# A change to a kernel

A Trainium2 kernel in raw Bass. Each change is traced through the code before it is run; then its result is given, and at the end why.

## The inputs

From the reference program:

~~~python
D_MODEL = 1024
BATCH = 1
SEQ = 256
DEPTH = 2
N_MIXERS = 4
N_META = 16
Q_BLOCK = 128
EPS = 1e-6
POOL_WINDOWS = (2, 4, 8, 16)
N_POOL_GROUPS = len(POOL_WINDOWS)
POOL_GROUP = D_MODEL // N_POOL_GROUPS
N_HEADS = 16
HEAD_DIM = D_MODEL // N_HEADS
MLA_HEADS = 16
MLA_Q_RANK = 384
MLA_KV_RANK = 256
MLA_NOPE = 64
MLA_ROPE = 32
MLA_V = 64
ROPE_THETA = 10000.0
D_FF = ((-(-8 * D_MODEL // 3) + 255) // 256) * 256
DEPTH_2 = 1
GRID_W = 64
CTX_LEN = 256
HEAD_DIM_2 = 64
NA_HEADS = 8
NA_WIDTH = NA_HEADS * HEAD_DIM_2
NA_WIN_H = 8
NA_WIN_W = 16
HY_WIDTH = D_MODEL // 2
HY_ORDER = 2
HY_SHORT = 3
HY_EMB = 33
HY_BANDS = (HY_EMB - 1) // 2
HY_FFN = 64
HY_FAST_DECAY = 0.3
HY_SLOW_DECAY = 1.5
HY_TARGET = 1e-2
HY_FILTER_SCALE = 0.008
HY_PROJ = (HY_ORDER + 1) * HY_WIDTH
FFN_HIDDEN = -(-(8 * D_MODEL) // (3 * 256)) * 256
N_MOD = 6
RMS_EPS = 1e-6
NEG_INF = -1e30
IN_WIDTH = 3 * NA_WIDTH + HY_PROJ + 2 * D_MODEL
_drawn_inputs = setup_inputs
def setup_inputs(seed=0):
    out = dict(first_inputs(seed))
    for name, value in second_inputs(seed + 1).items():
        if name != "x":
            out[name + "_2"] = value
    return out
def setup_inputs(seed=0):
    import zlib
    import numpy as np
    out = dict(_drawn_inputs(seed))
    spreads = {}
    factors = {'norm_mix': 2.685,
     'norm_ffn': 3.273,
     'pool_scale': 3.194,
     'final_norm': 2.719,
     'norm1_g_2': 8.0,
     'norm2_g_2': 31.6,
     'na_rpb_2': 64.0,
     'hy_conv_b_2': 8.0,
     'hy_sin_freq_2': 8.0,
     'final_g_2': 7.871}
    for name, (base, spread) in spreads.items():
        noise = np.random.default_rng([zlib.crc32(name.encode()), seed]).standard_normal(out[name].shape)
        drawn = base * np.exp(spread * noise) if base else spread * noise
        out[name] = __import__('jax').numpy.asarray(drawn.astype(out[name].dtype))
    for name, factor in factors.items():
        out[name] = (out[name] * factor).astype(out[name].dtype)
    return out
~~~

## The kernel

This version passes the check below. Parts that the changes do not touch are left out, as marked.

~~~python
import math
from contextlib import ExitStack
import numpy as np
from concourse import mybir
from concourse.alu_op_type import AluOpType as ALU
F32 = mybir.dt.float32
F32R = mybir.dt.float32r
ACT = mybir.ActivationFunctionType
D = 1024
KT = 8
T0 = 272
T1 = 256
# ... lines 13 to 26 left out
ROWS = ((16, 128), (0, 16), (144, 128))
# ... lines 28 to 31 left out
def constants():
    c = np.zeros((128, NCONST), np.float32)
    c[:, C_ID:C_ID + 128] = np.eye(128)
    c[:, C_ONE:C_ONE + 128] = 1.0 / D
# ... lines 36 to 38 left out
    for g, w in enumerate(WINDOWS):
# ... lines 40 to 90 left out
def weight_tiles(T):
# ... lines 92 to 95 left out
    def ffn(i, first, gate_up, down):
        rows = {m: first + k for k, m in enumerate(gate_up)}
        rows_dn = {e: first + len(gate_up) + k for k, e in enumerate(down)}
# ... lines 99 to 129 left out
    slot, before, had = [], [], {}
# ... lines 131 to 140 left out
def build(nc, T):
# ... lines 142 to 144 left out
    psum = ctx.enter_context(nc.psum_tensor("psum", [128, 8, 512], F32))
    spans, mem, memr = [], [], []
    def place(tensors, off, n, p0, p1):
        k = max(i for i, s in enumerate(spans) if s <= off)
        assert off + n <= (spans + [WORDS])[k + 1]
        return tensors[k][p0:p1, off - spans[k]:off - spans[k] + n]
    def f(off, n, p0=0, p1=128):
        return place(mem, off, n, p0, p1)
    def r(off, n, p0=0, p1=128):
        return place(memr, off, n, p0, p1)
# ... lines 155 to 174 left out
    GC, GA2, G2N = (top.take(8) for _ in range(3))
    SCR = top.at
    spans += [RAW, HI, H, SCR]
    for tensors, name, dtype in ((memr, "memr", F32R), (mem, "mem", F32)):
        with ExitStack() as held:
            for k, s0 in enumerate(spans):
# ... lines 181 to 185 left out
    HTOK = st.take(3 * D)
    XH, XL = st.take(3 * D), st.take(3 * D)
    NALL = NBAND + 4 * T0 + 4 * 16
    BAND, BH = st.take(NALL), st.take(NALL)
    BL = BH + NBAND + 4 * T0
# ... lines 191 to 203 left out
    FTMP = [[[fa[i].take(FN[i]) for _ in range(4)] for _ in range(2)] for i in range(3)]
    FCOL = [fa[2].take(2) for _ in range(2)]
    sb = Area(SCR, FFN_LIMIT)
    QH, QL = [sb.take(256) for _ in range(2)], [sb.take(256) for _ in range(2)]
    KH, KL = [sb.take(T0) for _ in range(2)], [sb.take(T0) for _ in range(2)]
    TQ, TK, TV = sb.take(256), sb.take(T0), [sb.take(T0) for _ in range(2)]
    VH, VL, VM = ([sb.take(256) for _ in range(2)], [sb.take(256) for _ in range(2)], [sb.take(128) for _ in range(2)])
    Z1 = 192
    ZN = Z1 + T0
    BETA, KEEP, LATER, ATT = ([sb.take(ZN + 1) for _ in range(2)] for _ in range(4))
# ... lines 214 to 216 left out
    CTX, RC, CU = ex.take(8 * T1), ex.take(T1), [ex.take(T1) for _ in range(2)]
    SQA2, SQT2 = ex.take(T1), [ex.take(T1) for _ in range(2)]
# ... lines 219 to 225 left out
    KCH, KCL, KXH, KXL = (z5.take(4 * T1) for _ in range(4))
    QN, QR = ([z5.take(T1) for _ in range(2)] for _ in range(2))
    NB, NMASK = [z5.take(768) for _ in range(2)], z5.take(384)
    z5.at = max(z5.at, FREE_SC + 7 * 1024)
    FREE_AV = z5.at
    VCH, VCL, VXH, VXL = (z5.take(2 * 512) for _ in range(4))
    PX = [z5.take(512) for _ in range(4)]
    TMP = [z5.take(T1) for _ in range(4)] + [RSTD]
# ... lines 234 to 261 left out
    def pb(b, n=512, p0=0, p1=128, at=0):
        return psum[p0:p1, b, at:at + n]
# ... lines 264 to 274 left out
    htok_in = [sem(f"htok_in{i}") for i in range(3)]
# ... lines 276 to 281 left out
    band_mm, p_hi, p_lo, pool_mm, h_new = sems("band_mm p_hi p_lo pool_mm h_new")
# ... lines 283 to 298 left out
    nb_zero, nb_done, ns_mm, ns_least, ns_exp, ns_norm, nt_mm, pt_hi, pt_lo, na_mm, yn_hi, yn_lo, gate_act = sems(
        "nb_zero nb_done ns_mm ns_least ns_exp ns_norm nt_mm pt_hi pt_lo na_mm yn_hi yn_lo gate_act")
    table_hi, table_lo, fl_mm, fl_dve, pm_hi, sp_mm, ks_done = sems(
        "table_hi table_lo fl_mm fl_dve pm_hi sp_mm ks_done")
    dt_mm, dt_dve, y_hi, back_mm, back_dve, back_hi = sems(
        "dt_mm dt_dve y_hi back_mm back_dve back_hi")
    ma_mm, mg_dve, mg_pool, m_hi, m_lo, sh_dve, sh_act, sh_lo = sems(
        "ma_mm mg_dve mg_pool m_hi m_lo sh_dve sh_act sh_lo")
    gain_act, end_mm, end_act, end_dve, end_out = sems("gain_act end_mm end_act end_dve end_out")
    tiles, entries = weight_tiles(T)
    slot, before = slots()
    entry_of = {x: e for e, (kind, x) in enumerate(entries) if kind == "tile"}
    kv_order = {W_KV + j: k for k, j in enumerate(range(8))}
    freed, taken = [], []
    n = 0
    for d in range(W_END):
        if d in kv_order:
            freed.append((kv_freed, kv_order[d] + 1))
        else:
            n += 1
            freed.append((w_freed, n))
    n_ada = 0
    for kind, x in entries:
        if kind == "ada":
            n_ada += 1
            taken.append((ada_done, n_ada))
        else:
            taken.append((w_lo_pool, x + 1) if x < POOL_LO else (w_lo, x + 1 - POOL_LO))
    low = {x: taken[e] for x, e in entry_of.items()}
    def raw(e):
        return f(RAW + (e % NRAW) * SLOT, tiles[entries[e][1]][1] if entries[e][0] == "tile" else SLOT)
    def w_of(d):
        return HI + slot[d] * SLOT, LO + slot[d] * SLOT
    def mix_w(step):
        return W_MIX + MIX_TILES.index(step)
    bank_of = {}
    def tensor(pe):
        owner, held, at = [None] * 8, set(), [0]
        def bank(key, evicted, value):
            b = at[0]
            while b in held:
                b = (b + 1) % 8
            at[0] = (b + 1) % 8
            if owner[b]:
                pe.wait_ge(*owner[b])
            owner[b] = (evicted, value)
            bank_of[key] = b
            return b
        def mm(out, a, b, start, stop):
            return pe.matmul(out, a, b, start=start, stop=stop)
        def mm3(out, wh, wl, xh, xl, start, stop):
            mm(out, wh, xh, start, False)
            mm(out, wh, xl, False, False)
            return mm(out, wl, xh, False, stop)
        def heads(out, qh, ql, kh, kl, n):
            for k, (a, b) in enumerate(((qh, kh), (qh, kl), (ql, kh))):
                for h in range(2):
                    p0, p1 = 64 * h, 64 * h + 64
                    last = mm(out(h), r(a, 128, p0, p1), r(b, n, p0, p1), k == 0, k == 2)
            return last
        def tr(out, in_, p=128):
            return pe.transpose(out, in_, ident[0:p, 0:p])
        def weights(d):
            pe.wait_ge(*low[d])
            return w_of(d)
        def product(out, d, xh, xl, kts=range(KT), at=0):
            wh, wl = w_of(d)
            for kt in kts:
                last = mm3(out, r(wh + 128 * (kt - at), 128), r(wl + 128 * (kt - at), 128), xh(kt), xl(kt), kt == 0, kt == KT - 1)
            return last
        def mean_square(root, s, n):
            b = bank(("ms", root), root_done, root)
            pe.wait_ge(cst_in, 16)
            pe.wait_ge(sq_add, 6 * (s + 1))
            mm(pb(b, n), ones, f(SQA, n), True, False)
            pe.wait_ge(sq_act, 8 * (s + 1))
            mm(pb(b, n), ones, f(SQT[1], n), False, True).then_inc(ms_mm, 1)
        def pooled(i):
            g = i // 2
            pe.wait_ge(x_lo, (3, 6, 9, 9)[g])
            b = bank(("p", i), p_lo, i + 1)
            def x(half, src, n):
                return r(half + D * src + 128 * i, 128, 0, n)
            fb = r(BH + NBAND + T0 * g, T0, 0, 16)
            mm(pb(b, T0), x(XH, 1, 16), fb, True, False)
            mm(pb(b, T0), x(XL, 1, 16), fb, False, False)
            mm(pb(b, 16), x(XH, 1, 16), r(BL + 16 * g, 16, 0, 16), False, False)
            for src, at, n in ((0, 16, 144), (2, 144, 128)):
# ... lines 387 to 393 stand in the diff
            pe.wait_ge(p_lo, 2 * g + 2)
            for m in range(2):
                b = bank(("pm", 2 * g + m), h_new, 2 * g + m + 1)
                for k in range(2):
                    o = 256 * k + 128 * m
                    last = mm3(pb(b, T0), r(wh + o, 128), r(wl + o, 128), a_hi(2 * g + k), a_lo(2 * g + k), k == 0, k == 1)
                last.then_inc((pool_mm, w_freed)[m], 1)
        pe.wait_ge(pre_pool, 1)
        at[0] = 1
        for k in range(NWARM):
            mm(pb(0), f(WARM, 128), f(WARM, 512), True, True)
        pe.wait_ge(pre_pool, 3)
        for i in range(4):
            pooled(i)
        pool_mix(0)
        pooled(4)
        pooled(5)
        pool_mix(1)
        pooled(6)
        pooled(7)
        pool_mix(2)
        pool_mix(3)
        def gate_up(i, m, s=None):
            d, n = W_FFN[i] + 2 * m, FNA[i]
            pairs = (("g", d, gate_ev), ("u", d + 1, up_ev))
            def xh(kt):
                return a_hi(kt, 0, n)
            def xl(kt):
                return a_lo(kt, 0, n)
            if s is None:
                for key, t, ev in pairs:
                    weights(t)
                    b = bank((key, i, m), ev, NF * i + m + 1)
                    product(pb(b, n), t, xh, xl).then_inc(w_freed, 1)
                return
            for kt in range(KT):
                for key, t, ev in pairs:
                    if kt == 0:
                        weights(t)
                        bank((key, i, m), ev, NF * i + m + 1)
                    pe.wait_ge(n_lo, KT * s + kt + 1)
                    last = product(pb(bank_of[key, i, m], n), t, xh, xl, [kt])
                    if kt == KT - 1:
                        last.then_inc(w_freed, 1)
        def down(i, stage):
            n = FN[i]
            for m in range(KT):
                b = bank(("d", i, m), h_new, KT * stage + m + 1)
                kt = 0
                for c, cnt in enumerate((8, 7, 7)):
                    wh, wl = weights(W_FFN[i] + 2 * NF + 3 * m + c)
                    for j in range(cnt):
                        if m == 0:
                            pe.wait_ge(hid_lo, NF * i + kt + 1)
                        last = mm3(pb(b, n), r(wh + 128 * j, 128), r(wl + 128 * j, 128), r(HH[i] + kt * n, n),
                                   r(HL[i] + kt * n, n), kt == 0, kt == NF - 1)
                        kt += 1
                    last.then_inc(w_freed, 1)
        gate_up(0, 0, 0)
        gate_up(0, 1)
        mean_square(1, 0, T0)
        for m in range(2, NF):
            gate_up(0, m)
        down(0, 1)
        def qkv(p, s=None):
            parts = (("q", q_ev, NMETA, T1), ("k", k_ev, 0, T0), ("v", v_ev, 0, T0))
            for kts in ([range(KT)] if s is None else [[kt] for kt in range(KT)]):
                for a, (key, ev, n0, n) in enumerate(parts):
                    d = W_SB + 3 * p + a
                    if kts[0] == 0:
                        weights(d)
                        bank((key, p), ev, p + 1)
                    if s is not None:
                        pe.wait_ge(n_lo, KT * s + kts[0] + 1)
                    last = product(pb(bank_of[key, p], n), d, lambda kt: a_hi(kt, n0, n), lambda kt: a_lo(kt, n0, n), kts)
                    if kts[-1] == KT - 1:
                        last.then_inc(w_freed, 1)
        def v_turn(p):
            k = p % 2
            b = bank(("vt", p), vt_lo, 2 * p + 2)
            pe.wait_ge(v_ev, p + 1)
# ... lines 475 to 492 left out
        def attend(p):
# ... lines 494 to 500 left out
            mm(pb(b), r(VM[k], 128), r(AM, 512), False, True).then_inc(av_mm, 1)
# ... lines 502 to 543 left out
        def filter_layer(n, w, x, k):
            b = bank(("fil", n), fil_dve, 7 * n + 1)
            mm(pb(b, T1, 0, 64), f(w, 64, 0, k), f(x, T1, 0, k), True, True).then_inc(fil_mm, 1)
# ... lines 547 to 549 left out
        for m in range(2, NF):
            gate_up(1, m)
            if m == 13:
# ... lines 553 to 555 left out
                mm(pb(b, T1), ones, f(SQA, T1), True, False)
                mm(pb(b, T1), ones, f(SQT[1], T1), False, True).then_inc(ms_mm, 1)
# ... lines 558 to 590 left out
        for i in range(KT):
            gemm(W_KV + i, ("cx", i), kc_lo if i < 4 else v_cp, i % 4 + 1, ctx_hi, ctx_lo, (c_lo, 1)).then_inc(cx_mm, 1)
            if i == 0:
# ... lines 594 to 596 left out
                mm(pb(b1, T1), ones, f(SQA, T1), True, False)
                mm(pb(b1, T1), ones, f(SQT[1], T1), False, True).then_inc(fin_mm, 1)
                pe.wait_ge(sq2_add, 6)
                pe.wait_ge(sq2_act, 8)
                mm(pb(b2, T1), ones, f(SQA2, T1), True, False)
                mm(pb(b2, T1), ones, f(SQT2[1], T1), False, True).then_inc(fin_mm, 1)
# ... lines 603 to 642 left out
        def filter_tile(n):
            for t in range(2):
                for d in range(2):
                    b = bank(("fl", n, t, d), fl_dve, 13 * n + 7 * t + d + 1)
                    o = W3S + 1024 * d + 512 * n
                    mm(pb(b), r(HID2 + 128 * t, 128), r(o, 512), True, False)
                    mm(pb(b), r(HID2 + T1 + 128 * t, 128), r(o, 512), False, True).then_inc(fl_mm, 1)
# ... lines 650 to 797 left out
        for q in range(2):
            mm(pb(b, 1, at=q), f(SQA + 128 * q, 128), ones[:, 0:1], True, False)
            last = mm(pb(b, 1, at=q), f(SQT[1] + 128 * q, 128), ones[:, 0:1], False, True)
        last.then_inc(end_mm, 1)
        b = bank("end2", end_out, 5)
        for q in range(2):
            pe.wait_ge(end_dve, q + 2)
            last = mm(pb(b, 128, at=128 * q), ones, f(DIAG + 128 * q, 128), True, True)
        last.then_inc(end_mm, 1)
    def vector(dve):
# ... lines 808 to 840 left out
        for i in range(2):
            n = ROWS[i][1]
            row = f(HTOK + D * i, D, 0, n)
            dve.wait_ge(htok_in[i], 16)
            dve.tensor_tensor_reduce(out=f(XL + D * i, D, 0, n), in0=row, in1=row, scale=1.0 / D, scalar=0.0,
# ... lines 846 to 848 left out
        def scaled_low(c):
            for i in range(3):
                o, w, n = D * i + XCOLS[c][0], XCOLS[c][1], ROWS[i][1]
                dve.wait_ge(x_hi, 3 * c + i + 1)
                dve.scalar_tensor_tensor(r(XL + o, w, 0, n), f(HTOK + o, w, 0, n), f(SS + 6 + i, 1, 0, n),
# ... lines 854 to 896 left out
        def ffn(i, root, after, hook=None):
# ... lines 898 to 1039 left out
        def filter_layer(n, bias):
# ... lines 1041 to 1048 left out
            for j, c in enumerate((PI_HI, PI_MID, PI_LO)):
# ... lines 1050 to 1271 left out
        def filter_tile(n):
            c = 13 * n
            for t in range(2):
# ... lines 1275 to 1291 left out
                for i, x in enumerate((pl, hb)):
# ... lines 1293 to 1296 left out
        def transform(n):
            for ft in range(2):
# ... lines 1299 to 1313 left out
                for i, x in enumerate((t1, t3)):
# ... lines 1315 to 1338 left out
            dve.tensor_tensor(z, pb(bank_of["bt", t]), f(X1T + 512 * t, 512), ALU.mult).then_inc(back_dve, 1)
            dve.wait_ge(back_hi, t + 1)
            minus(r(UL + 512 * t, 512), z, rf(UH + 512 * t, 512)).then_inc(back_dve, 1)
        used(27)
        transform(1)
        used(31)
        dve.wait_ge(conv_done, 24)
        for j in range(4):
            z = f(SPARE[j % 2] + T1 * (j // 2), T1)
            dve.wait_ge(back_mm, j + 3)
            dve.tensor_tensor(z, pb(bank_of["bf", j], T1), f(X2 + T1 * j, T1), ALU.mult).then_inc(back_dve, 1)
            dve.wait_ge(back_hi, j + 3)
            minus(r(YHYL + T1 * j, T1), z, rf(YHYH + T1 * j, T1)).then_inc(back_dve, 1)
        used(32)
        def merged_low(i):
            dve.wait_ge(m_hi, i + 1)
            minus(r(ML + T1 * i, T1), f(MRG[i % 2][0], T1), rf(MH + T1 * i, T1)).then_inc(m_lo, 1)
        for i in range(KT):
            t1, t2 = (f(o, T1) for o in MRG[i % 2])
            dve.wait_ge(ma_mm, i + 1)
            dve.wait_ge(gate_act, 9 + i)
            if i > 1:
                dve.wait_ge(m_lo, i - 1)
            dve.tensor_tensor(t1, pb(bank_of["ma", i], T1), f(GATE[i], T1), ALU.mult).then_inc(mg_dve, 1)
            dve.wait_ge(*freed[W_MIXO + i])
            dve.tensor_tensor(t2, pb(bank_of["mb", i], T1), f(GATE[8 + i], T1), ALU.mult).then_inc(mg_dve, 1)
            if i:
                merged_low(i - 1)
            used(33 + i)
        merged_low(KT - 1)
        for o in (AH, AL):
            dve.memset(rf(o, KT * T0).rearrange("p (k t) -> p k t", k=KT)[:, :, T1:T1 + 2], 0.0).then_inc(sh_dve, 1)
        dve.wait_ge(sh_act, 1)
        minus(column(r, AL), f(MOD + 24, 8).rearrange("p (k t) -> p k t", t=1), column(rf, AH)).then_inc(sh_lo, 1)
        for m in range(KT):
            dve.wait_ge(*freed[W_OUT + m])
            dve.scalar_tensor_tensor(hx(m, NMETA, T1), pb(bank_of["out", m], T1), f(MOD + 16 + m, 1), hx(m, NMETA, T1),
                                     ALU.mult, ALU.add).then_inc(h_new, 1)
            if m:
                norm_low(3, m - 1, f(G2N + m - 1, 1), NMETA, T1)
                add_square(5, m - 1, T1)
            if m == KT - 1:
                norm_low(3, m, f(G2N + m, 1), NMETA, T1)
            if m != KT - 2:
                low_halves((W_OUT + 7, W_OUT + 10, W_OUT + 11, W_FFN[2] + 6)[m // 2])
        def after_last(m, product):
            dve.scalar_tensor_tensor(hx(m, NMETA, T1), product, f(MOD + 40 + m, 1), hx(m, NMETA, T1),
                                     ALU.mult, ALU.add).then_inc(h_new, 1)
            if m:
                add_square(6, m - 1, T1)
        ffn(2, 5, after_last)
        dve.wait_ge(end_act, 1)
        dve.reciprocal(f(TOK, 2), f(TOK, 2)).then_inc(end_dve, 1)
        dve.wait_ge(end_dve, 1)
        for q in range(2):
            dve.tensor_scalar(f(DIAG + 128 * q, 128), ident, f(TOK + q, 1), float(D), ALU.mult, ALU.mult).then_inc(end_dve, 1)
        dve.wait_ge(end_mm, 2)
        for i, n in OUTS:
            each = f(HG + T1 * i, n * T1).rearrange("p (k t) -> p k t", k=n)
            scale = pb(bank_of["end2"], T1).rearrange("p (o t) -> p o t", o=1).broadcast_to((128, n, T1))
            dve.wait_ge(gain_act, i + n)
            dve.tensor_tensor(each, each, scale, ALU.mult).then_inc(end_out, 1)
    def scalar(act):
        place = [0]
        def high_halves(end):
            while place[0] < min(end, W_END):
                d = place[0]
                e, n, (oh, ol) = entry_of[d], tiles[d][1], w_of(d)
                place[0] += 1
                act.wait_ge(raw_in[e % NRAW], 16 * (e // NRAW + 1))
                if before[d] is not None:
                    act.wait_ge(*freed[before[d]])
                if W_FFN[2] <= d < W_FFN[2] + NSPLIT - LENT:
                    act.wait_ge(m_lo, KT)
                act.activation(r(oh, n), raw(e), ACT.Copy).then_inc(w_hi, 1)
        def square(s, i, x, n):
            if i == 0 and s:
                act.wait_ge(*((ms_mm, s) if s < 5 else (fin_mm, 2) if s == 5 else (ms_mm, 5)))
            if i > 2:
                act.wait_ge(sq_add, 6 * s + i - 2)
# ... lines 1419 to 1424 stand in the diff
        act.wait_ge(htok_in[2], 16)
        act.activation(f(XL + 2 * D, D, 0, n), f(HTOK + 2 * D, D, 0, n), ACT.Square, bias=0.0, scale=D ** -0.5,
                       accum_out=f(SS + 2, 1, 0, n)).then_inc(pre_act, 1)
        act.wait_ge(pre_dve, 3)
        act.wait_ge(pre_act, 1)
        act.activation(f(SS + 3, 3), f(SS, 3), ACT.Sqrt, bias=epsc).then_inc(pre_act, 1)
        act.wait_ge(pre_dve, 4)
        def scaled_high(c):
            for i in range(3):
                o, w, n = D * i + XCOLS[c][0], XCOLS[c][1], ROWS[i][1]
                copy(r(XH + o, w, 0, n), f(HTOK + o, w, 0, n), f(SS + 6 + i, 1, 0, n)).then_inc(x_hi, 1)
        def pooled_high(i):
            act.wait_ge(band_mm, i + 1)
            copy(a_hi(i), pb(bank_of["p", i], T0), vec("norm_mix0", i)).then_inc(p_hi, 1)
        def norm_high(s, h, i, gain, n0, n):
            act.wait_ge(h_new, KT * h + i + 1)
            copy(a_hi(i, 0, n), hx(i, n0, n), gain).then_inc(n_hi, 1)
        def pool_norm(g):
            act.wait_ge(*freed[W_POOL + g])
            for j in (2 * g, 2 * g + 1):
                norm_high(0, 0, j, vec("norm_ffn0", j), 0, T0)
        scaled_high(0)
        high_halves(1)
        scaled_high(1)
        high_halves(2)
        act.wait_ge(vec_in, 16)
        pooled_high(0)
        pooled_high(1)
        scaled_high(2)
        high_halves(4)
        pooled_high(2)
        pooled_high(3)
        high_halves(5)
        pooled_high(4)
        pooled_high(5)
        pool_norm(0)
        high_halves(6)
        pooled_high(6)
        pooled_high(7)
        pool_norm(1)
        pool_norm(2)
        pool_norm(3)
        high_halves(W_FFN[0] + 4)
        for j in range(KT):
            square(0, j, hx(j), T0)
        high_halves(W_FFN[0] + 6)
        def ffn(i, root, after, hook=None):
            n, base, shift = FN[i], W_FFN[i], i == 2
            for m in range(NF):
                k, c = m % 2, NF * i + m + 1
                TT, SSL, UU, GG = FTMP[i][k]
                if m == 0:
                    high_halves(base + 10)
                    act.wait_ge(ms_mm, root)
                    act.activation(f(SROOT, n), pb(bank_of["ms", root], n), ACT.Sqrt, bias=epsc).then_inc(root_done, 1)
                if i == 0 and m == 2:
                    act.wait_ge(c_in, 16)
                    act.activation(f(SILC, 2048), f(SILC, 2048), ACT.Silu).then_inc(silc_done, 1)
                act.wait_ge(gate_ev, c)
                if m >= 2:
                    act.wait_ge(prod_done, c - 2)
                act.activation(f(SSL, n), f(TT, n), ACT.Silu, bias=f(FCOL[k], 1) if shift else 0.0).then_inc(silu_done, 1)
                if 0 < m < NF - 1:
                    high_halves(base + 2 * (m + 1) + 6)
                act.wait_ge(prod_done, c)
                copy(r(HH[i] + m * n, n), f(GG, n)).then_inc(hid_hi, 1)
                if hook:
                    hook(m)
            high_halves(base + 2 * NF + 6)
            for m in range(KT):
                d = base + 2 * NF + 3 * m
                high_halves(d + 7)
                after(m)
                if hook or m != KT - 2:
                    high_halves(d + 9)
        def after_ffn0(m):
            norm_high(1, 1, m, vec("norm_mix1", m), 0, T0)
            square(1, m, hx(m), T0)
        ffn(0, 1, after_ffn0)
        def qk_high(p):
# ... lines 1505 to 1820 left out
        used(27)
        transform(1)
        for m in range(11, 15):
            gate(m)
            used(17 + m)
        for j in range(4):
            act.wait_ge(back_dve, 2 * j + 5)
            copy(r(YHYH + T1 * j, T1), f(SPARE[j % 2] + T1 * (j // 2), T1)).then_inc(back_hi, 1)
        gate(15)
        used(32)
        def merged_high(i):
            act.wait_ge(mg_pool, i + 1)
            copy(r(MH + T1 * i, T1), f(MRG[i % 2][0], T1)).then_inc(m_hi, 1)
        for i in range(KT):
            if i:
                merged_high(i - 1)
            used(33 + i)
        merged_high(KT - 1)
        act.wait_ge(sh_dve, 2)
        copy(column(r, AH), f(MOD + 24, 8).rearrange("p (k t) -> p k t", t=1)).then_inc(sh_act, 1)
        for m in range(KT):
            norm_high(3, 4, m, f(G2N + m, 1), NMETA, T1)
            square(5, m, hx(m, NMETA, T1), T1)
            if m != KT - 2:
                high_halves((W_OUT + 7, W_OUT + 10, W_OUT + 11, W_FFN[2] + 6)[m // 2])
        def after_last(m):
            act.wait_ge(h_new, 5 * KT + m + 1)
            if m == KT - 2:
                act.activation(f(SROOT, 1), epsc, ACT.Sqrt)
            square(6, m, hx(m, NMETA, T1), T1)
            copy(f(HG + T1 * m, T1), hx(m, NMETA, T1), vec("final_g", m)).then_inc(gain_act, 1)
        ffn(2, 5, after_last)
        act.wait_ge(end_mm, 1)
        act.activation(f(TOK, 2), pb(bank_of["end1"], 2), ACT.Sqrt, bias=epsc).then_inc(end_act, 1)
    def gpsimd(pool):
        pool.memset(f(WARM, 512), 0.0).then_inc(pre_pool, 1)
        pool.wait_ge(first_in, 32)
        pool.tensor_copy(r(BH + NBAND, NALL - NBAND, 0, 16), f(BAND + NBAND, NALL - NBAND, 0, 16)).then_inc(pre_pool, 1)
        pool.wait_ge(band_in, 16)
        pool.tensor_copy(r(BH, NBAND), f(BAND, NBAND)).then_inc(pre_pool, 1)
        for d in range(POOL_LO):
            n, (oh, ol) = tiles[d][1], w_of(d)
            pool.wait_ge(w_hi, d + 1)
            pool.tensor_tensor(r(ol, n), raw(entry_of[d]), rf(oh, n), ALU.subtract).then_inc(w_lo_pool, 1)
        pool.wait_ge(h_new, 2 * KT)
        for o in VM:
            pool.memset(rf(o, 128), 0.0).then_inc(sb_clear, 1)
        pool.memset(rf(AM, 512), 0.0).then_inc(sb_clear, 1)
        for o in KEEP:
            pool.memset(f(o + ZN, 1), 1.0).then_inc(sb_clear, 1)
        for p in range(8):
            for h in range(2):
                pool.wait_ge(sig_done, 4 * p + 2 * h + 2)
                if p:
                    pool.wait_ge(turn_mm, p)
                for x, (c, n) in enumerate(((0, 144), (Z1, T0))):
                    pool.wait_ge(scan_done, 4 * p + 2 * h + x + 1)
                    pool.tensor_tensor(f(ATT[h] + c, n), f(BETA[h] + c, n), f(LATER[h] + c, n), ALU.mult).then_inc(att_done, 1)
        pool.wait_ge(h_new, 4 * KT)
        pool.wait_ge(c_lo, KT)
        for o in NB:
            pool.memset(f(o + 384, 384), 0.0).then_inc(nb_zero, 1)
        for h in range(8):
            if h == 0:
                pool.wait_ge(tables_in, 32)
            pool.wait_ge(nb_in[h % 2], 16 * (h // 2 + 1))
            pool.tensor_tensor(f(NB[h % 2], 384), f(NB[h % 2], 384), f(NMASK, 384), ALU.add).then_inc(nb_done, 1)
        for i in range(KT):
            t1, t2 = (f(o, T1) for o in MRG[i % 2])
            pool.wait_ge(mg_dve, 2 * i + 2)
            pool.tensor_tensor(t1, t1, t2, ALU.add).then_inc(mg_pool, 1)
    def sync(sp):
        place = [0]
        def raws(end):
            while place[0] <= entry_of[min(end, W_END) - 1]:
                e = place[0]
                kind, x = entries[e]
                place[0] += 1
                if e >= NRAW:
                    sp.wait_ge(*taken[e - NRAW])
# ... lines 1901 to 1907 stand in the diff
        sp.dma_start(f(BAND, NBAND), T["band"]).then_inc(band_in, 16)
        raws(1)
        sp.dma_start(f(VEC, NVEC), T["vecs"]).then_inc(vec_in, 16)
        raws(4)
        sp.dma_start(f(H, KT * T0), T["ht"]).then_inc(h_in, 16)
        raws(6)
        sp.dma_start(f(CST, NCONST), T["cst"]).then_inc(cst_in, 16)
        raws(9)
        sp.dma_start(f(SILC, 2048), T["c2"].partition_broadcast(128)).then_inc(c_in, 16)
        raws(W_FFN[1] + 16)
        sp.wait_ge(*freed[W_SBO + 7])
        sp.dma_start(f(CTX, 8 * T1), T["ctx"]).then_inc(ctx_in, 16)
        sp.dma_start(f(FZ, T1, 0, 33), T["hy_z"]).then_inc(fz_in, 16)
        sp.dma_start(f(FW1, 64, 0, 33), T["hy_w1"]).then_inc(fz_in, 16)
        sp.dma_start(f(FW2, 64, 0, 64), T["hy_w2"]).then_inc(fz_in, 16)
        raws(W_MIX + 4)
        sp.wait_ge(h_new, 4 * KT)
        sp.wait_ge(c_lo, KT)
        sp.dma_start(f(ROPE, 2 * T1), T["rope"]).then_inc(tables_in, 16)
        sp.dma_start(f(NMASK, 384), T["na_mask"]).then_inc(tables_in, 16)
        sp.wait_ge(nb_zero, 2)
        bias(0)
        bias(1)
        for p, end in enumerate((14, 19, 20)):
            raws(W_MIX + end)
            sp.wait_ge(ns_least, 4 * p + 4)
            bias(2 * p + 2)
            bias(2 * p + 3)
        raws(W_MIX + 23)
        sp.wait_ge(ns_mm, 8)
        sp.wait_ge(ns_least, 16)
        sp.dma_start(f(W3R, 2048, 0, 64), T["hy_w3"]).then_inc(w3_in, 16)
        sp.dma_start(f(MATR, 1024), T["dft_k"]).then_inc(dft_in, 16)
        raws(W_MIX + 24)
        sp.wait_ge(nt_mm, 16)
        sp.dma_start(f(DEC, 1024), T["decay"]).then_inc(decay_in, 16)
        sp.wait_ge(na_mm, 4)
        sp.dma_start(f(ROW, 1024, 0, 1), T["hy_bias"]).then_inc(decay_in, 16)
        sp.wait_ge(table_lo, 2)
        sp.dma_start(f(MATR, 1024), T["dft_s"]).then_inc(dft_in, 16)
        raws(W_END)
        for k, (i, n) in enumerate(OUTS):
            sp.wait_ge(end_out, k + 1)
            sp.dma_start(T["out"][:, T1 * i:T1 * (i + n)], f(HG + T1 * i, n * T1)).then_inc(out_done, 16)
        sp.wait_ge(out_done, 16 * len(OUTS))
    with nc.Block() as block:
        block.tensor(tensor)
        block.vector(vector)
        block.scalar(scalar)
        block.gpsimd(gpsimd)
        block.sync(sync)
def layout(inp):
    g = {k: np.asarray(v) for k, v in inp.items()}
    A = np.ascontiguousarray
    def tiles(w):
        k, m = w.shape
        return A(w.reshape(k // 128, 128, m // 128, 128).transpose(2, 1, 0, 3).reshape(m // 128, 128, k))
    def cols(v):
        return v.reshape(-1, 128).T
    def pad(v):
        return np.concatenate([v, np.zeros(128 - v.size, np.float32)])[:, None]
    h = np.concatenate([g["meta"], g["x"][0]], axis=0)
    o = {"htok": A(h), "ht": A(h.T.reshape(8, 128, T0).transpose(1, 0, 2).reshape(128, 8 * T0))}
    o["cst"], o["band"], o["pool_first"], o["pool_rest"] = constants()
    v = {"norm_mix0": cols(g["norm_mix"][0]), "norm_mix1": cols(g["norm_mix"][1]),
         "norm_ffn0": cols(g["norm_ffn"][0]), "norm_ffn1": cols(g["norm_ffn"][1]),
         "pool_scale": cols(g["pool_scale"][0]), "final_norm": cols(g["final_norm"]),
         "norm1_g": cols(g["norm1_g_2"][0]), "norm2_g": cols(g["norm2_g_2"][0]), "final_g": cols(g["final_g_2"]),
         "b_ada": cols(g["b_ada_2"][0]), "conv_w": cols(g["hy_conv_w_2"][0]), "conv_b": cols(g["hy_conv_b_2"][0]),
         "hy_b1": pad(g["hy_ffn_b1_2"][0]), "hy_b2": pad(g["hy_ffn_b2_2"][0]), "hy_freq": pad(g["hy_sin_freq_2"][0])}
    o["vecs"] = A(np.concatenate([v[n] for n, _ in _VECS], axis=1))
    o["c2"] = A(np.concatenate([g["c_2"][0], g["c_ctx_2"]]))
    o["pool_w"] = A(g["pool_w"][0].reshape(4, 2, 128, 256).transpose(0, 2, 1, 3).reshape(4, 128, 512))
    for k, last in (("gate", "ffn_w1_2"), ("up", "ffn_w3_2"), ("down", "ffn_w2_2")):
        o["w_" + k] = A(np.stack([tiles(g["ffn_w_" + k][i]) for i in range(2)] + [tiles(g[last][0])]))
    o["sb_qkv"] = tiles(g["sb_w_qkv"][0])
    o["sb_o"] = tiles(g["sb_w_o"][0])
    o["w_in"], o["w_out"] = tiles(g["w_in_2"][0]), tiles(g["w_out_2"][0])
    o["w_mix_o"] = A(np.concatenate([tiles(g["w_na_o_2"][0]), tiles(g["w_hy_o_2"][0])], axis=2))
    o["ctx"] = A(g["ctx_2"][0].T.reshape(8, 128, T1).transpose(1, 0, 2).reshape(128, 8 * T1))
# ... lines 1988 to 1993 left out
def kernel(**inputs):
# ... lines 1995 to 1998 left out
    T = {k: nc.dram_tensor("in_" + k, a.shape, F32, kind="ExternalInput").ap() for k, a in arrays.items()}
# ... lines 2000 to 2002 left out
    return np.ascontiguousarray(got.reshape(128, 8, T1).transpose(2, 1, 0).reshape(1, T1, D))
~~~

## The check

Each version is built for the chip and then run in the instruction-level simulator with its race detector on. The run must end, and the outputs must be finite and agree with the reference within bounds. A version can fail by a data race, a semaphore race, a deadlock, NaN or inf, wrong values, a read of memory that it has not written, or a refusal by the build. The simulator fills memory that was never written with NaN and refuses most reads of bytes that still belong to an earlier tile.

## Change 1, to the kernel above

~~~diff
--- before.py
+++ after.py
@@ -387,7 +387,7 @@
                 mm(pb(b, n, at=at), x(XH, src, 128), r(BH + 144 * g, n), False, False)
                 last = mm(pb(b, n, at=at), x(XL, src, 128), r(BH + 144 * g, n), False, src == 2)
             last.then_inc(band_mm, 1)
-            if i < 4:
+            for _ in range(2 if i < 4 else 1):
                 mm(pb(0), r(BH, 128), r(BH, 512), True, True)
         def pool_mix(g):
             wh, wl = weights(W_POOL + g)
@@ -1419,6 +1419,9 @@
             act.activation(f(SQT[i % 2] if i else SQA, n), x, ACT.Square).then_inc(sq_act, 1)
         def copy(out, in_, scale=1.0):
             return act.activation(out, in_, ACT.Copy, bias=0.0, scale=scale)
+        for i in (2, 1):
+            lo, n = ROWS[i]
+            act.dma_start(f(HTOK + D * i, D, 0, n), T["htok"][lo:lo + n]).then_inc(htok_in[i], 16)
         act.wait_ge(pre_dve, 1)
         act.activation(f(SS + 9, 1), f(SS + 10, 1), ACT.Sqrt)
         n = ROWS[2][1]
@@ -1901,7 +1904,7 @@
                 sp.dma_start(raw(e), tiles[x][0] if kind == "tile" else T["w_ada"][x]).then_inc(raw_in[e % NRAW], 16)
         def bias(h):
             sp.dma_start(f(NB[h % 2], 384), T["bias"][h]).then_inc(nb_in[h % 2], 16)
-        for i, (lo, n) in enumerate(ROWS):
+        for i, (lo, n) in enumerate(ROWS[:1]):
             sp.dma_start(f(HTOK + D * i, D, 0, n), T["htok"][lo:lo + n]).then_inc(htok_in[i], 16)
         sp.dma_start(f(BAND + NBAND, 4 * T0, 0, 16), T["pool_first"]).then_inc(first_in, 16)
         sp.dma_start(f(BAND + NBAND + 4 * T0, 4 * 16, 0, 16), T["pool_rest"]).then_inc(first_in, 16)
~~~

### Trace

1. The diff, hunk by hunk.
 - Hunk 1, `pooled(i)`: for i < 4 the filler matmul `mm(pb(0), r(BH, 128), r(BH, 512), True, True)` is issued twice instead of once, and for i >= 4 once instead of never. It touches PSUM bank 0 and reads BH columns 0..511.
 - Hunk 2, `scalar`: two `act.dma_start` calls are added, i = 2 then 1, writing `HTOK + D*i` and incrementing `htok_in[2]`, `htok_in[1]` by 16.
 - Hunk 3, `sync`: the HTOK loop shrinks to `ROWS[:1]`, so only i = 0 stays on that queue.

2. Hunks 2 and 3 together. ROWS = ((16,128),(0,16),(144,128)). Sync loads i = 0: rows 16..143, 128 partitions. Scalar loads i = 2: lo 144, n 128, and i = 1: lo 0, n 16. Each part is written once. Destinations are HTOK+2048 and HTOK+1024, D wide, disjoint columns. The old enumeration gave the same index, lo and n.

3. Are the waits still met? Each `htok_in[i]` has one DMA adding 16. Readers: `dve.wait_ge(htok_in[i], 16)` for i = 0, 1, and `act.wait_ge(htok_in[2], 16)`. One semaphore per transfer, so no two transfers share a count. The Trainium skill's DMA page says only the full 16 means landed; the waits ask 16.

4. Does a later reader depend on an order the sync queue gave? `scaled_high` on scalar reads HTOK for all i after `pre_dve` reaches 4, which follows DVE's waits on parts 0 and 1 and scalar's own wait on part 2. `scaled_low` waits `x_hi`, downstream of that. The DVE reads of part 2 are therefore behind scalar's `x_hi` increments. Closed by `htok_in` waits plus `pre_dve`.

5. Is the scalar DMA legal? The skill's DMA page gives ACT as an HWDGE issuer; this is a plain F32 copy without cast. Both new calls stand before `act.wait_ge(pre_dve, 1)`, so nothing precedes them that could block. `lo, n = ROWS[i]` binds n, and `n = ROWS[2][1]` follows and rebinds it to 128. Could the local names `lo`, `i` shadow something in `scalar`? `square` and `copy` take arguments; `low` is another name. `place` in `scalar` is its own list. Nothing is disturbed.

6. HTOK memory at the start: does anything earlier in the kernel write those bytes? The `f` view is at HTOK, taken from `st`. The old DMAs on sync also had no wait before them, and the first printed pool write is WARM. The new start is equally the beginning of the program, with no earlier owner.

7. Hunk 1: filler count. i = 0..3 give 2 each, i = 4..7 one each: 12 fillers against 4. No `then_inc`, so no semaphore value moves. BH columns 0..511 must be written and waited for: `pool.tensor_copy(r(BH, NBAND)...)` raises `pre_pool` to 3, and tensor has `pe.wait_ge(pre_pool, 3)` before the first `pooled`. Is BH still the same data at i = 4..7? BH is in the `st` area; something could overwrite it once the band matmuls finish.

8. Bank 0 for i < 4. `at[0] = 1` precedes, so `pooled(0..3)` get banks 1, 2, 3, 4. `pool_mix(0)`: `bank(("pm",0))` 5, `("pm",1)` 6. `pooled(4)` takes bank 7. Then `pooled(5)` takes bank 0: `b = at[0]` is 0 after (7+1)%8, owner None.

9. So in `pooled(5)`, b = 0. Its group writes `pb(0, T0)`, the last matmul does `.then_inc(band_mm, 1)`, bringing band_mm to 6, and the new filler then writes `pb(0)` with start True, over all 512 columns, after it in queue order. The reader is `pooled_high(5)`: `act.wait_ge(band_mm, 6)` then `copy(a_hi(5), pb(bank_of["p", 5], T0), ...)`, reading bank 0. The filler carries no wait for that read.

10. Does anything order filler 5 against the read? Tensor's next wait of interest is in `pool_mix(1)`, on `p_lo`, after the filler. The scalar copy starts once band_mm is 6, with the filler issued directly behind. So the filler writes bank 0 while or before scalar reads it: unordered write and read of columns 0..271, on the same bank and quadrants. The skill's PSUM page says two engines on one bank and quadrant at once raise a collision. Values would also be BH products rather than pooled sums.

11. The filler in `pooled(4)` writes bank 0, free then. In `pooled(6)`, bank 1, and `pooled(7)`, bank 2, the fillers again write bank 0; `pool_mix(1)` has waited `p_lo` 4 only, which does not cover p 5, and its banks are 3 and 4 (`held` is empty). The low-half reader of bank 0 is exposed as well. The old `if i < 4` ended the fillers just before bank 0 came into use.

12. Ranking: the DMA move closes at the `htok_in` waits. The filler against `pooled_high(5)` is unordered on every schedule, and a race detector meets it before any output comparison could show wrong values. Forecast: a data race on PSUM bank 0.

Verdict before the run: it fails with a data race (chance of passing: 4 in 100).

### Result

The version failed with a data race.

~~~text
PsumBankConflict: PSUM bank conflict (core 0): Activation READ(psum) and the earlier PE WRITE(psum) both use PSUM bank 0, partitions 0-31, and nothing orders them: the earlier instruction is PE instruction #74 and engine Activation is only synchronized with PE instructions through #73.
Prior Instruction I-135 :  PE Matmult out=[dt.float32@psum_set:[[4096, 128], [1, 512]]] in=[dt.float32r@memr3_set+10944:[[21180, 128], [1, 512]], dt.float32r@memr3_set+10944:[[21180, 128], [1, 128]]] start_tensor_calc=True stop_tensor_calc=True tile_size=(128, 128) tile_position=(0, 0) 
Current Instruction I-12117 : ACT Activation wait:S[band_mm]>=6 out=[dt.float32r@memr2_set+3536:[[9092, 128], [1, 272]]] in=[dt.float32@psum_set:[[4096, 128], [1, 272]], 0, dt.float32@mem2_set+6966:[[9092, 128], [1, 1]], 0] func=ActivationFunctionType.Copy  update:S[p_hi]++1
~~~

## Trying a fix

Steps 8 to 10 found it. PE instruction #73 is the matmul that raises `band_mm` to 6; #74 (I-135) is the filler behind it, writing `pb(0)`. I-12117 is `pooled_high(5)` reading bank 0. Fillers 6 and 7 repeat the slip; each needs a bank already granted, before its group.

~~~diff
--- before.py
+++ after.py
@@ -376,6 +376,8 @@
         def pooled(i):
             g = i // 2
+            b = bank(("p", i), p_lo, i + 1)
+            for _ in range(2 if i < 4 else 1):
+                mm(pb(b), r(BH, 128), r(BH, 512), True, True)
             pe.wait_ge(x_lo, (3, 6, 9, 9)[g])
-            b = bank(("p", i), p_lo, i + 1)
             def x(half, src, n):
                 return r(half + D * src + 128 * i, 128, 0, n)
@@ -388,6 +390,4 @@
                 last = mm(pb(b, n, at=at), x(XL, src, 128), r(BH + 144 * g, n), False, src == 2)
             last.then_inc(band_mm, 1)
-            for _ in range(2 if i < 4 else 1):
-                mm(pb(0), r(BH, 128), r(BH, 512), True, True)
         def pool_mix(g):
             wh, wl = weights(W_POOL + g)
~~~

All 12 fillers stay, each in the bank its own group is about to use, after `bank` has waited for the former reader. The group's first matmul starts afresh, so filler values vanish, and `band_mm` now also covers every filler read of BH. Taking the bank before the `x_lo` wait adds no cycle, since `pooled(6)` and `pooled(7)` need only `p_lo` 3 and 4. The remaining risk is a left-out overwriter of BH or a hidden fault in the DMA move. Chance of passing: 92 in 100.

The patched version passed the check.

The run confirms that the race is gone with all 12 fillers and the moved loads kept; the patched version was not run on a chip. It cures the fault. It gives up the fillers between `pooled(3)` and `pool_mix(0)`, between `pooled(5)` and `pool_mix(1)`, and between `pooled(7)` and `pool_mix(2)`. "after `bank` has waited for the former reader" is not true of each: `pooled(0)` to `pooled(5)` take banks with no owner, so only `pooled(6)` and `pooled(7)` meet that wait.

## Why change 1 failed

A wait on a matmul's increment covers the matmuls the tensor queue issued up to it, so a matmul behind that increment is free against the reader unless something first orders the tensor queue after that reader. In the original kernel `if i < 4` ended the fillers before any group owned bank 0.

A chip could be harmed: the Trainium skill's PSUM page says such an overlap raises PSUM_COLLISION and that readers mostly get wrong data. A filler landing first would replace the pooled sums (not run).

The trace in hindsight. Steps 8 to 10 decided it. Step 11 is false in "`pooled(6)`, bank 1, and `pooled(7)`, bank 2" and in giving `pool_mix(1)` "banks are 3 and 4": the code issues `pool_mix(1)` before them, so it takes 1 and 2, and `pooled(6)` and `pooled(7)` take 3 and 4. Its further exposure, later fillers into bank 0 with `p_lo` awaited only to 4, stands in the code (not run alone); the patched version lacks it. Step 7 left open whether `BH` is overwritten, and step 4 partly rests on left-out `pre_dve` lines. The patched version keeps the moved loads and still reads `BH` in all 12 fillers, now ahead of each group's `band_mm` increment; its pass settles both for that version in the simulator.

To carry over. When a dummy matmul into a fixed PSUM bank is issued in more trips, run the rotating bank allocator to the new trips and check whether that bank holds a group's result whose reader the queue has not waited for. A matmul placed after the increment its reader waits on is not covered by that wait.
